# A change to a kernel

A Trainium2 kernel in Tile. Each change is traced through the code before it is run; then its result is given, and at the end why.

## The inputs

From the reference program:

~~~python
D_MODEL = 1024
BATCH = 1
SEQ = 1024
DEPTH = 2
GRID_W = 64
CTX_LEN = 256
N_EVEN = (DEPTH + 1) // 2
N_ODD = DEPTH // 2
EPS = 1e-6
ROPE_THETA = 10000.0
Q_BLOCK = 128
MOD_STD = 0.5
D_RNN = D_MODEL // 2
LRU_BLOCKS = 8
LRU_BS = D_RNN // LRU_BLOCKS
LRU_CONV_W = 4
LRU_PAD = (1, 2)
RG_C = 8.0
LRU_A_MIN = 0.9
LRU_A_MAX = 0.999
MLA_HEADS = 8
MLA_NOPE = 64
MLA_ROPE = 32
MLA_V = (D_MODEL - D_RNN) // MLA_HEADS
MLA_Q_RANK = 3 * D_MODEL // 8
MLA_KV_RANK = D_MODEL // 4
IN_AB = 2 * D_RNN + MLA_Q_RANK + MLA_KV_RANK + MLA_ROPE
DIFF_HEADS = 8
DIFF_DH = D_MODEL // (2 * DIFF_HEADS)
IN_C = 3 * D_MODEL
D_FF = 2816
FFN_CONV_W = 3
FFN_PAD = (1, 1)
kernel_name = 'hybrid_rglru_mla_diffattn_convffn_dit'
~~~

The reference program's inputs, by name, type and shape:

~~~text
x: float32 [1, 1024, 1024]
c: float32 [1, 1024]
ctx: float32 [1, 256, 1024]
c_ctx: float32 [1024]
w_mod: float32 [2, 1024, 6144]
b_mod: float32 [2, 6144]
g_norm1: float32 [2, 1024]
g_norm2: float32 [2, 1024]
w_in_ab: float32 [1, 1024, 1696]
lru_conv_w: float32 [1, 4, 512]
lru_conv_b: float32 [1, 512]
lru_gate_w: float32 [1, 2, 2, 8, 64, 64]
lru_gate_b: float32 [1, 2, 2, 512]
lru_lambda: float32 [1, 2, 512]
mla_g_q: float32 [1, 384]
mla_g_kv: float32 [1, 256]
mla_w_uq: float32 [1, 384, 768]
mla_w_ukv: float32 [1, 256, 1024]
mla_gq_nope: float32 [1, 64]
mla_gk_nope: float32 [1, 64]
mla_gq_rope: float32 [1, 32]
mla_gk_rope: float32 [1, 32]
w_out_ab: float32 [1, 1024, 1024]
w_in_c: float32 [1, 1024, 3072]
diff_gq: float32 [1, 64]
diff_gk: float32 [1, 64]
diff_lam: float32 [1, 4, 64]
diff_g_out: float32 [1, 128]
w_out_c: float32 [1, 1024, 1024]
ffn_w_up: float32 [2, 1024, 5632]
ffn_conv_w: float32 [2, 3, 2816]
ffn_conv_b: float32 [2, 2816]
ffn_w_down: float32 [2, 2816, 1024]
~~~

## The kernel

This version passes the check below. Parts that the changes do not touch are left out, as marked.

~~~python
import math
from contextlib import ExitStack
import numpy as np
import concourse.bass as bass
import concourse.bacc as bacc
import concourse.tile as tile
from concourse import mybir
from concourse.masks import make_identity
from concourse.bass_utils import run_bass_kernel_spmd
F32 = mybir.dt.float32
F32R = mybir.dt.float32r
AF = mybir.ActivationFunctionType
ALU = mybir.AluOpType
AX = mybir.AxisListType
MUL, ADD, SUB = ALU.mult, ALU.add, ALU.subtract
P = 128
D = 1024
KT = D // P
SEQ, CTX = 1024, 256
NTX, NTC = SEQ // P, CTX // P
NT = NTX + NTC
TOK = SEQ + CTX
EPS = 1e-6
DFF = 2816
NF = DFF // P
# ... lines 26 to 33 left out
for _name, _w in (
    ("c", 8), ("cc", 8), ("g1", 16), ("g2", 16), ("lcw", 16), ("lcb", 4),
    ("lgb", 16), ("lam", 8), ("gq", 3), ("gkv", 2), ("gqn", 1), ("gkn", 1),
    ("gout", 1), ("fcw", 2 * 3 * NF), ("fcb", 2 * NF),
# ... lines 38 to 41 left out
class K:
    def __init__(self, tc, io):
        self.tc, self.nc, self.io = tc, tc.nc, io
    def sb(self, stack, name, **kw):
        return stack.enter_context(self.tc.tile_pool(name=name, bufs=1, reuse_waits="tile", **kw))
    def ps(self, stack, name):
        return self.sb(stack, name, space=bass.MemoryType.PSUM)
    def round_to(self, eng, out, x):
        nc = self.nc
        if eng == "p":
            nc.gpsimd.tensor_scalar(out, x, 1.0, 1.0, op0=MUL, op1=MUL)
        elif eng == "a":
            nc.scalar.copy(out, x)
        else:
            nc.vector.tensor_copy(out, x)
# ... lines 57 to 63 stand in the diff
        pool = pool or self.W
        hi = pool.tile([P, 1024], F32R, tag="wh", bufs=bufs, name="wh")
        lo = pool.tile([P, 1024], F32R, tag="wl", bufs=bufs, name="wl")
        self.round_to(heng, hi[:, :n], raw[:, :n])
        self.rest(leng, lo[:, :n], raw[:, :n], hi[:, :n])
        return hi, lo
    def mm3(self, out, a, b, start, stop):
        mm = self.nc.tensor.matmul
        mm(out, a[0], b[0], start=start, stop=False)
        mm(out, a[1], b[0], start=False, stop=False)
        mm(out, a[0], b[1], start=False, stop=stop)
    def rstd(self, pool, ms, n, p=P):
# ... lines 76 to 81 left out
        nc.vector.tensor_scalar(t[:p, :n], t[:p, :n], -0.5, 1.5, op0=MUL, op1=ADD)
# ... lines 83 to 88 left out
    def mod_chunk_pe(self, l, ch):
        nc, io = self.nc, self.io
        ps = self.PS.tile([P, 2, 512], F32, tag="p2", bufs=4, name="modps")
        brow = self.S.tile([1, 512], F32, tag="brow", bufs=1, name="brow")
        nc.sync.dma_start(brow, io["b_mod"][l:l + 1, ch * 512:(ch + 1) * 512])
        for u in range(4):
            raw = self.W.tile([P, 1024], F32, tag="wr", bufs=3, name="wr")
            nc.sync.dma_start(raw, io["w_mod"][l, ch, u])
            for kk in range(2):
                nc.tensor.matmul(ps[0:2, 0, :], self.sc[:, 2 * u + kk, :], raw[:, kk * 512:(kk + 1) * 512],
# ... lines 99 to 111 left out
    def mod_chunk_dve(self, pool, l, ch, nctx):
        nc, io = self.nc, self.io
        acc = [pool.tile([P, 512], F32, tag=f"macc{c}", bufs=1, name="macc") for c in range(nctx)]
        for c in range(nctx):
            nc.gpsimd.memset(acc[c], 0.0)
            nc.sync.dma_start(acc[c][0:1, :], io["b_mod"][l:l + 1, ch * 512:(ch + 1) * 512])
        for u in range(4):
            raw = self.W.tile([P, 1024], F32, tag="wr", bufs=3, name="wr")
            nc.sync.dma_start(raw, io["w_mod"][l, ch, u])
            for kk in range(2):
                for c in range(nctx):
                    nc.vector.scalar_tensor_tensor(acc[c], raw[:, kk * 512:(kk + 1) * 512],
                                                   self.sc[:, 2 * u + kk, c:c + 1], acc[c], op0=MUL, op1=ADD)
        which = ch // 2
        ps = self.PS.tile([P, 2, 512], F32, tag="p2", bufs=4, name="modps")
# ... lines 127 to 137 left out
    def mod_finish(self, l, half, c):
        a = self.C.tile([P, 8], F32, tag=f"A{l}{half}{c}", name="A")
        b = self.C.tile([P, 8], F32, tag=f"B{l}{half}{c}", name="B")
        o = 24 * half
        self.nc.vector.scalar_tensor_tensor(a, self.mcol[l][:, o + 8:o + 16, c], 1.0,
                                            self.col("g1" if half == 0 else "g2", 8 * l, 8), op0=ADD, op1=MUL)
        self.nc.vector.tensor_copy(b, self.mcol[l][:, o:o + 8, c])
        return a, b
    def ga(self, pool, l, half, c, tag):
# ... lines 147 to 171 stand in the diff
        def t(nm):
            return S.tile([P, 8], F32, tag="lp_" + nm, name=nm)
        ng, e, z, z2, s = t("ng"), t("e"), t("z"), t("z2"), t("s")
        nc.vector.tensor_scalar(ng, lam, -1.0, None, op0=MUL)
        nc.vector.tensor_tensor(e, lam, ng, op=ALU.min)
        nc.scalar.activation(e, e, AF.Exp)
        nc.vector.tensor_scalar(z, e, 2.0, None, op0=ADD)
# ... lines 179 to 183 left out
        for k in range(n - 2, 0, -2):
            nc.vector.tensor_mul(s, s, z2)
            nc.vector.tensor_scalar(s, s, 1.0 / k, None, op0=ADD)
        nc.vector.tensor_mul(s, s, z)
        nc.vector.tensor_scalar(ng, ng, 0.0, None, op0=ALU.max)
        nc.vector.scalar_tensor_tensor(s, s, 2.0, ng, op0=MUL, op1=ADD)
# ... lines 190 to 193 left out
    def lru(self, L, f, xr, gel):
        nc = self.nc
        xc = L.tile([P, TOK], F32, tag="xc", name="xc")
        nc.vector.tensor_scalar(xc, xr, self.col("lcw", 4 * f + 1), self.col("lcb", f), op0=MUL, op1=ADD)
        for tap, sh in ((0, -1), (2, 1), (3, 2)):
            for s, e in ((0, SEQ), (SEQ, TOK)):
                o0, o1 = (s - sh, e) if sh < 0 else (s, e - sh)
                nc.vector.scalar_tensor_tensor(xc[:, o0:o1], xr[:, o0 + sh:o1 + sh], self.col("lcw", 4 * f + tap),
                                               xc[:, o0:o1], op0=MUL, op1=ADD)
        xh = L.tile([P, TOK], F32R, tag="xh", name="xh")
        xl = L.tile([P, TOK], F32R, tag="xl", name="xl")
        self.round_to("p", xh, xc)
        self.rest("v", xl, xc, xh)
        gh, gl = self.unit(self.io["gate_w"][f])
        H = []
        for d in range(2):
            gates = []
            for g in range(2):
                out = L.tile([P, TOK], F32, tag=f"gate{g}", bufs=2 if g == 0 else 1, name="gate")
                gs = slice((2 * d + g) * P, (2 * d + g + 1) * P)
                w = (gh[:, gs], gl[:, gs])
                pa = self.PS.tile([P, 2, 512], F32, tag="p2", bufs=4, name="gpa")
                pb = self.PS.tile([P, 2, 512], F32, tag="p2", bufs=4, name="gpb")
                for o, c0, n in ((pa[:, 0, :], 0, 512), (pa[:, 1, :], 512, 512), (pb[:, 0, :256], 1024, 256)):
                    self.mm3(o, w, (xh[:, c0:c0 + n], xl[:, c0:c0 + n]), True, True)
                b = self.col("lgb", (2 * d + g) * 4 + f)
                nc.scalar.activation(out[:, 0:SEQ], pa.rearrange("p a b -> p (a b)"), AF.Sigmoid, bias=b)
                nc.scalar.activation(out[:, SEQ:TOK], pb[:, 0, :256], AF.Sigmoid, bias=b)
# ... lines 222 to 224 left out
            a = L.tile([P, TOK], F32, tag="a", name="a")
# ... lines 226 to 229 left out
            nc.vector.scalar_tensor_tensor(r, a, 1.0, r, op0=ADD, op1=MUL)
            nc.vector.tensor_mul(i, i, r)
            h = L.tile([P, TOK], F32, tag=f"h{d}", name="h")
            if d == 0:
                nc.vector.tensor_tensor_scan(h[:, SEQ:], a[:, SEQ:], i[:, SEQ:], 0.0, MUL, ADD)
# ... lines 235 to 244 left out
    def rope(self, pool, src, Ct, St, dst, H, half, eng):
# ... lines 246 to 250 left out
        eng.tensor_tensor(A, src, Ct.unsqueeze(1).to_broadcast(bc), op=MUL)
        eng.tensor_tensor(B, src, St.unsqueeze(1).to_broadcast(bc), op=MUL)
        def hv(t, i):
            return t.rearrange("p h (x y n) -> p h x y n", x=2, y=2)[:, :, :, i, :]
        for x in range(2):
# ... lines 256 to 258 left out
            eng.tensor_tensor(ax(dst, 1), ax(A, 1), ax(B, 0), op=ADD)
    def evacT(self, hi, lo, ps, scale):
        nc = self.nc
        if scale is None:
            nc.scalar.copy(hi, ps)
            self.rest("v", lo, ps, hi)
        else:
            nc.scalar.activation(hi, ps, AF.Copy, scale=scale)
            nc.vector.scalar_tensor_tensor(lo, ps, scale, hi.bitcast(F32), op0=MUL, op1=SUB)
    def layer0_front(self):
        nc, io, tc = self.nc, self.io, self.tc
        with ExitStack() as st:
            U = self.sb(st, "u0")
            uh = U.tile([P, KT, TOK], F32R, name="uh")
            ul = U.tile([P, KT, TOK], F32R, name="ul")
            with ExitStack() as st2:
                F = self.sb(st2, "front0")
                for ch in (2, 3, 0, 1):
                    self.mod_chunk_pe(0, ch)
                AB = [self.mod_finish(0, 0, c) for c in range(2)]
                for t in range(NT):
                    xt = F.tile([P, D], F32, tag="x", bufs=3, name="x")
                    nc.scalar.dma_start(xt, self.h0(t))
                    self.normT(F, xt, AB[t >= NTX], uh, ul, t * P)
            self.lru_prep()
            with ExitStack() as st2:
                L = self.sb(st2, "lru")
                def proj(f):
                    w = self.unit(io["w_in_fm"][f])
                    pa = self.PS.tile([P, 2, 512], F32, tag="p2", bufs=4, name="xpa")
                    pb = self.PS.tile([P, 2, 512], F32, tag="p2", bufs=4, name="xpb")
                    for o, c0, n in ((pa[:, 0, :], 0, 512), (pa[:, 1, :], 512, 512), (pb[:, 0, :256], 1024, 256)):
                        for k in range(KT):
                            self.mm3(o, [x[:, k * P:(k + 1) * P] for x in w],
                                     (uh[:, k, c0:c0 + n], ul[:, k, c0:c0 + n]), k == 0, k == KT - 1)
                    return pa.rearrange("p a b -> p (a b)"), pb[:, 0, :256]
                for f in range(4):
                    pa, pb = proj(f)
                    xr = L.tile([P, TOK], F32, tag="xr", name="xr")
                    nc.scalar.copy(xr[:, :SEQ], pa)
                    nc.scalar.copy(xr[:, SEQ:], pb)
                    pa, pb = proj(4 + f)
                    gel = L.tile([P, TOK], F32, tag="gel", bufs=2, name="gel")
                    nc.scalar.activation(gel[:, :SEQ], pa, AF.Gelu_apprx_tanh)
                    nc.scalar.activation(gel[:, SEQ:], pb, AF.Gelu_apprx_tanh)
                    self.lru(L, f, xr, gel)
                for wname, c0, n, per in (("w_in_q", 0, 384, 2), ("w_in_kv", 384, 288, 3)):
                    us = []
                    for u in range((KT + per - 1) // per):
                        kn = min(per, KT - u * per)
                        us.append(self.unit(io[wname][u][:, :kn * n]))
                    for t in range(NT):
                        ps = self.PS.tile([P, 2, 512], F32, tag="p2", bufs=4, name="latp")
                        for k in range(KT):
                            w = us[k // per]
                            o = (k % per) * n
                            self.mm3(ps[:, 0, :n], (uh[:, k, t * P:(t + 1) * P], ul[:, k, t * P:(t + 1) * P]),
                                     [x[:, o:o + n] for x in w], k == 0, k == KT - 1)
                        lt = L.tile([P, 384], F32, tag="lat", bufs=2, name="lat")
                        nc.scalar.copy(lt[:, :n], ps[:, 0, :n])
                        nc.sync.dma_start(self.lat_d[t * P:(t + 1) * P, c0:c0 + n], lt[:, :n])
    def mla_up(self):
        nc, io = self.nc, self.io
        with ExitStack() as st:
            M = self.sb(st, "mla")
            uq = [self.unit(io["w_uq"][k]) for k in range(3)]
            ukv = [self.unit(io["w_ukv"][k]) for k in range(2)]
            qcol = M.tile([P, 1], F32, tag="qcol", name="qcol")
            nc.vector.tensor_scalar(qcol, self.col("gqn"), 96 ** -0.5, None, op0=MUL)
            tabs = {}
            cos = M.tile([P, NTX, 32], F32, tag="cos", name="cos")
            sin = M.tile([P, NTX, 32], F32, tag="sin", name="sin")
            nc.sync.dma_start(cos, io["rope_mla"][0])
            nc.sync.dma_start(sin, io["rope_mla"][1])
            for nm in ("mla_gq_rope", "mla_gk_rope"):
                g = M.tile([P, 32], F32, tag="g" + nm, name="g")
                nc.sync.dma_start(g, io[nm].to_broadcast([P, 32]))
                C = M.tile([P, NTX, 32], F32, tag="C" + nm, name="Ct")
                Sn = M.tile([P, NTX, 32], F32, tag="S" + nm, name="St")
                nc.vector.tensor_mul(C, cos, g.unsqueeze(1).to_broadcast([P, NTX, 32]))
                nc.vector.tensor_mul(Sn, sin, g.unsqueeze(1).to_broadcast([P, NTX, 32]))
                tabs[nm] = (g, C, Sn)
            def post(t, pv, nope_out, rope_in, r, nm, H, rope_out):
                g, C, Sn = tabs[nm]
                if t < NTX:
# ... lines 344 to 346 left out
            for t in range(NT):
                lat = M.tile([P, 672], F32, tag="lat", bufs=3, name="lat")
                nc.sync.dma_start(lat, self.lat_d[t * P:(t + 1) * P, :])
                sq = M.tile([P, 1024], F32, tag="sq", bufs=2, name="sq")
                ss = M.tile([P, 3], F32, tag="ss3", bufs=2, name="ss3")
                for j, (c0, n) in enumerate(((0, 384), (384, 256), (640, 32))):
                    nc.scalar.activation(sq[:, :n], lat[:, c0:c0 + n], AF.Square, accum_out=ss[:, j:j + 1])
                    nc.vector.tensor_scalar(ss[:, j:j + 1], ss[:, j:j + 1], 1.0 / n, EPS, op0=MUL, op1=ADD)
                r3 = self.rstd(M, ss, 3)
                for j, (c0, n) in enumerate(((0, 384), (384, 256), (640, 32))):
                    nc.vector.tensor_scalar(lat[:, c0:c0 + n], lat[:, c0:c0 + n], r3[:, j:j + 1], None, op0=MUL)
                ps = self.PS.tile([P, 2, 512], F32, tag="p2", bufs=4, name="latT")
                psv = ps.rearrange("p a (b c) -> p (a b) c", c=P)
# ... lines 360 to 362 left out
                for k in range(5):
                    g = self.col("gq", k) if k < 3 else self.col("gkv", k - 3)
                    nc.tensor.transpose(psv[:, k, :], lat[:, k * P:(k + 1) * P], self.ident)
                    nc.vector.tensor_scalar(lv[:, k, :], psv[:, k, :], g, None, op0=MUL)
                nc.scalar.copy(lh, lv)
                self.rest("v", ll, lv, lh)
                pq = self.PS.tile([P, 2, 512], F32, tag="p2", bufs=4, name="pq")
                for b in range(2):
                    for k in range(3):
                        self.mm3(pq[:, b, :384], (lh[:, k, :], ll[:, k, :]),
                                 [x[:, b * 384:(b + 1) * 384] for x in uq[k]], k == 0, k == 2)
                pk = self.PS.tile([P, 2, 512], F32, tag="p2", bufs=4, name="pk")
                for b in range(2):
                    for k in range(2):
                        self.mm3(pk[:, b, :], (lh[:, 3 + k, :], ll[:, 3 + k, :]),
                                 [x[:, b * 512:(b + 1) * 512] for x in ukv[k]], k == 0, k == 1)
                ms = M.tile([P, 24], F32, tag="ms", bufs=2, name="ms")
                s4 = sq[:, :768].rearrange("p (a b) -> p a b", a=2)
                nc.scalar.activation(s4, pq[:, :, :384], AF.Square)
# ... lines 382 to 386 left out
                nc.scalar.activation(sq2, kv4[:, :, 0:64], AF.Square)
                nc.vector.reduce_sum(ms[:, 16:24], sq2, axis=AX.X)
                nc.vector.tensor_scalar(ms[:, 0:8], ms[:, 0:8], 1.0 / 64, EPS, op0=MUL, op1=ADD)
                nc.vector.tensor_scalar(ms[:, 8:16], ms[:, 8:16], 1.0 / 32, EPS, op0=MUL, op1=ADD)
# ... lines 391 to 416 left out
    def headsT(self, M, x, scale, dst, t):
        nc = self.nc
        ps = self.PS.tile([P, 2, 512], F32, tag="p2", bufs=4, name="hT")
        psv = ps.rearrange("p a (b c) -> p (a b) c", c=P)
# ... lines 421 to 425 left out
    def mla_attn(self):
        nc, tc = self.nc, self.tc
        with ExitStack() as st:
            A = self.sb(st, "att0")
            PS = self.ps(st, "att0p")
# ... lines 431 to 439 left out
            def emit(op, p):
# ... lines 441 to 443 left out
                ncol = nk * P
# ... lines 445 to 454 left out
                if op == "o":
                    os = A.tile([P, 256], F32, tag="os", bufs=2, name="os")
                    nc.scalar.copy(os, X["po"][:, :256])
# ... lines 458 to 462 left out
                Y = units.setdefault((p, i), {})
                if op[0] == "S":
                    j = "abc".index(op[1])
                    c0 = 512 * j
                    n = min(512, ncol - c0)
                    if j == 0:
                        Y["S"] = PS.tile([P, 1536], F32, tag="S", bufs=2, name="S")
                    if n > 0:
                        b0 = k0 * P + c0
                        q, k = heads[h]["q"], heads[h]["k"]
                        self.mm3(Y["S"][:, c0:c0 + n], [q[:, x, t * P:(t + 1) * P] for x in range(2)],
                                 [k[:, x, b0:b0 + n] for x in range(2)], True, True)
                elif op[0] == "m":
                    Y["m"] = A.tile([P, 1], F32, tag="m", bufs=4, name="m")
                    nc.vector.tensor_reduce(Y["m"], Y["S"][:, :ncol], axis=AX.X, op=ALU.max, negate=True)
                elif op[0] == "e":
                    Y["p"] = A.tile([P, TOK], F32, tag="p", bufs=4, name="p")
                    Y["s"] = A.tile([P, 1], F32, tag="s", bufs=4, name="s")
                    nc.scalar.activation(Y["p"][:, :ncol], Y["S"][:, :ncol], AF.Exp, bias=Y["m"], accum_out=Y["s"])
# ... lines 482 to 484 left out
                elif op[0] == "n":
                    nc.gpsimd.tensor_scalar(Y["p"][:, :ncol], Y["p"][:, :ncol], Y["r"], 1.0, op0=MUL, op1=MUL)
                else:
# ... lines 488 to 491 left out
                    if op[0] == "T":
                        Y["T", g] = PS.tile([P, 512], F32, tag="tp", bufs=2, name="tp")
# ... lines 494 to 497 left out
                    if "wh" not in X:
                        X["wh"] = A.tile([P, NT, 256], F32R, tag="wh", bufs=2, name="wh")
                        X["wl"] = A.tile([P, NT, 256], F32R, tag="wl", bufs=2, name="wl")
                    src = Y["T", g][:, :n * P].rearrange("p (a b) -> p a b", b=P)
                    at = (slice(None), slice(4 * g, 4 * g + n), slice(i * P, (i + 1) * P))
                    if op[0] == "h":
                        nc.scalar.copy(X["wh"][at], src)
                    else:
                        self.rest("v", X["wl"][at], src, X["wh"][at])
# ... lines 507 to 509 left out
                self.pipeline(ORDER0, 40, 5, {1: "k", 2: "q", 3: "v"}, load, emit)
    def pipeline(self, order, npair, per, loads, load, emit):
        order = [(op, int(lag)) for op, lag in (x.split(":") for x in order.split())]
        for step in range(npair + max(lag for _, lag in order)):
            h, i = divmod(step, per)
            if i in loads and h + 1 < npair // per:
                load(h + 1, loads[i])
# ... lines 517 to 587 stand in the diff
                    for f in range(f0, f0 + gn):
                        wa = self.unit(io["ffn_up"][l, f])
                        wg = self.unit(io["ffn_up"][l, NF + f])
                        pg = self.PS.tile([P, 2, 512], F32, tag="p2", bufs=4, name="pg")
                        pa = self.PS.tile([P, 2, 512], F32, tag="p2", bufs=4, name="pa")
                        pcs = {}
                        for ps, w, n in ((pg, wg, ncol), (pa, wa, ntok)):
                            pcs[id(ps)] = pieces(n)
# ... lines 596 to 602 stand in the diff
                        where = []
                        for s0, sn, left, right in segs:
                            if left:
                                nc.vector.tensor_copy(g[:, o - 1:o], keep[:, f:f + 1])
                            else:
                                nc.vector.memset(g[:, o - 1:o], 0.0)
                            where.append((o, src, sn))
                            take = sn + (1 if right else 0)
                            for b, (c0, m) in enumerate(pieces(ncol)):
                                lo, hi = max(c0, src), min(c0 + m, src + take)
                                if lo < hi:
                                    nc.scalar.copy(g[:, o + lo - src:o + hi - src], pg[:, b, lo - c0:hi - c0])
# ... lines 615 to 617 left out
                            src += sn
                        if not halo:
                            nc.vector.memset(g[:, o - 1:o], 0.0)
                        gc = F.tile([P, 644], F32, tag="gc", bufs=2, name="gc")
                        cw = [self.col("fcw", (l * 3 + j) * NF + f) for j in range(3)]
                        m = tot - 2
                        nc.vector.tensor_scalar(gc[:, 1:1 + m], g[:, 1:1 + m], cw[1], self.col("fcb", l * NF + f),
                                                op0=MUL, op1=ADD)
# ... lines 626 to 633 stand in the diff
                                lo, hi = max(c0, src), min(c0 + m, src + sn)
                                if lo < hi:
                                    nc.vector.tensor_mul(hv[:, lo:hi], gc[:, o + lo - src:o + hi - src],
                                                         pa[:, b, lo - c0:hi - c0])
# ... lines 638 to 651 stand in the diff
                            nc.sync.dma_start(dst(t0), hts[i])
# ... lines 653 to 660 stand in the diff
            U = self.sb(st, "u1")
            uh = U.tile([P, KT, TOK], F32R, name="uh")
            ul = U.tile([P, KT, TOK], F32R, name="ul")
# ... lines 664 to 670 stand in the diff
            with ExitStack() as st2:
                M = self.sb(st2, "proj1")
                tabs = {}
                cos = M.tile([P, NTX, 64], F32, tag="cos", name="cos")
                sin = M.tile([P, NTX, 64], F32, tag="sin", name="sin")
                def table(nm):
                    nc.sync.dma_start(cos, io["rope_diff"][0])
                    nc.sync.dma_start(sin, io["rope_diff"][1])
                    g = M.tile([P, 64], F32, tag="g", name="g")
                    nc.sync.dma_start(g, io[nm].to_broadcast([P, 64]))
                    if nm == "diff_gq":
                        nc.vector.tensor_scalar(g, g, 64 ** -0.5, None, op0=MUL)
                    gb = g.unsqueeze(1).to_broadcast([P, NTX, 64])
                    nc.vector.tensor_mul(cos, cos, gb)
                    nc.vector.tensor_mul(sin, sin, gb)
                    return g
                for blk in (4, 5, 2, 3, 0, 1):
                    if blk == 2:
                        g = table("diff_gk")
                    if blk == 0:
                        cos = M.tile([P, NTX, 64], F32, tag="cos", name="cos")
                        sin = M.tile([P, NTX, 64], F32, tag="sin", name="sin")
                        g = table("diff_gq")
                    us = [self.unit(io["w_in_c"][blk, u]) for u in range(4)]
                    for t in range(NT if blk >= 2 else NTX):
                        ps = self.PS.tile([P, 2, 512], F32, tag="p2", bufs=4, name="pj")
                        for k in range(KT):
                            o = (k % 2) * 512
                            self.mm3(ps[:, 0, :], (uh[:, k, t * P:(t + 1) * P], ul[:, k, t * P:(t + 1) * P]),
                                     [x[:, o:o + 512] for x in us[k // 2]], k == 0, k == KT - 1)
                        row = slice(t * P, (t + 1) * P)
                        half = slice((blk % 2) * 512, (blk % 2 + 1) * 512)
                        if blk >= 4:
                            vst = M.tile([P, 512], F32, tag="vst", bufs=2, name="vst")
                            nc.scalar.copy(vst, ps[:, 0, :])
                            nc.sync.dma_start(self.dv_d[row, half], vst)
                            continue
                        sq = M.tile([P, 8, 64], F32, tag="sq", bufs=1, name="sq")
                        p3 = ps[:, 0, :].rearrange("p (h d) -> p h d", d=64)
                        nc.scalar.activation(sq, p3, AF.Square)
                        ms = M.tile([P, 8], F32, tag="ms", bufs=2, name="ms")
                        nc.vector.reduce_sum(ms, sq, axis=AX.X)
                        nc.vector.tensor_scalar(ms, ms, 1.0 / 64, EPS, op0=MUL, op1=ADD)
# ... lines 714 to 717 left out
                        if t < NTX:
# ... lines 719 to 726 left out
                        hs = slice(4 * (blk % 2), 4 * (blk % 2) + 4)
                        for x in range(2):
                            for m in range(2):
                                dst = self.dk_d[:, hs, x, m, row] if blk >= 2 else self.dq_d[x, :, hs, m, row]
                                nc.sync.dma_start(dst, o[64 * m:64 * m + 64, x].bitcast(F32))
    def lam_prep(self):
        nc, S = self.nc, self.S
        raw = self.W.tile([P, 1024], F32, tag="wr", bufs=3, name="lv")
        nc.sync.dma_start(raw[:, 0:256], self.io["diff_lam"].to_broadcast([P, 256]))
        lv = raw[:, 0:256].rearrange("p (a b) -> p a b", b=64)
        pr = raw[:, 256:384].rearrange("p (a b) -> p a b", b=64)
# ... lines 738 to 743 left out
        nc.vector.tensor_scalar(self.nlam, self.nlam, -LAM_INIT, None, op0=ADD)
        self.gout = self.C.tile([P, 1], F32, tag="gouts", name="gouts")
        nc.vector.tensor_scalar(self.gout, self.col("gout"), 1.0 - LAM_INIT, None, op0=MUL)
    def diff_attn(self):
        nc, tc = self.nc, self.tc
        with ExitStack() as st:
            A = self.sb(st, "att1")
            PS = self.ps(st, "att1p")
            s0 = A.tile([P, 8, NTX], F32, tag="s0", name="s0")
            heads, units = {}, {}
            def load(h, what):
                H = heads.setdefault(h, {})
                if what == "k":
                    H["k"] = A.tile([P, 2, 2, TOK], F32R, tag="k", bufs=2, name="k")
# ... lines 758 to 765 left out
            def emit(op, p):
# ... lines 767 to 769 left out
                Y = units.setdefault((p, i), {})
                if op[0] == "S":
                    m, j = int(op[1]), "abc".index(op[2])
                    c0, n = 512 * j, min(512, TOK - 512 * j)
# ... lines 774 to 778 left out
                elif op[0] == "m":
                    m = int(op[1])
                    Y["m", m] = A.tile([P, 1], F32, tag=f"m{m}", bufs=4, name="m")
                    nc.vector.tensor_reduce(Y["m", m], Y["S", m][:, :TOK], axis=AX.X, op=ALU.max, negate=True)
                elif op[0] == "e":
                    m = int(op[1])
                    Y["p", m] = A.tile([P, TOK], F32, tag=f"p{m}", bufs=4 - m, name="p")
                    if m:
                        Y["s"] = A.tile([P, 1], F32, tag="s", bufs=4, name="s")
                    nc.scalar.activation(Y["p", m], Y["S", m][:, :TOK], AF.Exp, bias=Y["m", m],
                                         accum_out=Y["s"] if m else s0[:, h, t:t + 1])
# ... lines 790 to 796 left out
                elif op[:2] == "pb":
                    nc.gpsimd.tensor_tensor(Y["p", 0], Y["p", 0], Y["p", 1], op=ADD)
                elif op[0] == "T":
                    g = int(op[1])
                    Y["T", g] = PS.tile([P, 512], F32, tag="tp", bufs=2, name="tp")
                    for k in range(min(4, NT - 4 * g)):
                        nc.tensor.transpose(Y["T", g][:, k * P:(k + 1) * P],
                                            Y["p", 0][:, (4 * g + k) * P:(4 * g + k + 1) * P], self.ident)
                elif op[0] == "h":
                    g = int(op[1])
                    n = min(4, NT - 4 * g)
                    if "w" not in Y:
                        Y["w"] = A.tile([P, TOK], F32, tag="w", bufs=4, name="w")
                    c = slice(4 * g * P, (4 * g + n) * P)
                    nc.scalar.copy(Y["w"][:, c], Y["T", g][:, :n * P])
                elif op[0] == "V":
                    j = int(op[1])
                    if j == 0:
                        Y["po"] = PS.tile([P, 512], F32, tag="tp", bufs=2, name="po")
                    for k in range(5 * j, 5 * j + 5):
                        nc.tensor.matmul(Y["po"][:, :P], Y["w"][:, k * P:(k + 1) * P], heads[h]["v"][:, k, :],
                                         start=(k == 0), stop=(k == NT - 1))
                else:
                    os = A.tile([P, P], F32, tag="os", bufs=2, name="os")
                    nc.scalar.copy(os, Y["po"][:, :P])
# ... lines 822 to 828 left out
    def yT1(self, O, t):
        nc = self.nc
        o = O.tile([P, 8, P], F32, tag="yr", bufs=2, name="yr")
        nc.sync.dma_start(o, self.do_d[t * P:(t + 1) * P, :].rearrange("p (h d) -> p h d", d=P))
        sq = O.tile([P, 8, P], F32, tag="ysq", bufs=1, name="ysq")
        nc.scalar.activation(sq, o, AF.Square)
        ms = O.tile([P, 8], F32, tag="yms", bufs=2, name="yms")
        nc.vector.reduce_sum(ms, sq, axis=AX.X)
        nc.vector.scalar_tensor_tensor(ms, ms, 1.0 / P, self.es0[:, t, :], op0=MUL, op1=ADD)
        r = self.rstd(O, ms, 8)
        nc.vector.tensor_mul(o, o, r.unsqueeze(2).to_broadcast([P, 8, P]))
        ps = self.PS.tile([P, 2, 512], F32, tag="p2", bufs=4, name="otp")
        psv = ps.rearrange("p a (b c) -> p (a b) c", c=P)
        for k in range(KT):
            nc.tensor.transpose(psv[:, k, :], o[:, k, :], self.ident)
# ... lines 844 to 850 stand in the diff
            self.C = self.sb(st, "const")
            self.S = self.sb(st, "small")
            self.W = self.sb(st, "weights")
# ... lines 854 to 862 stand in the diff
            self.ident = C.tile([P, P], F32, name="ident")
            make_identity(nc, self.ident)
            self.ones = C.tile([P, 2], F32, name="ones")
            nc.vector.memset(self.ones, 1.0)
            self.mhalf = C.tile([P, 16], F32, name="mhalf")
            nc.vector.memset(self.mhalf, -0.5)
            self.cols = C.tile([P, NCOL], F32, name="cols")
            nc.sync.dma_start(self.cols, io["cols"])
            self.mcol = [C.tile([P, 48, 2], F32, tag=f"mcol{l}", name="mcol") for l in range(2)]
            self.es0 = C.tile([P, NTX, 8], F32, name="es0")
            self.sc = C.tile([P, KT, 2], F32, name="sc")
            for c, nm in enumerate(("c", "cc")):
                v = self.col(nm, 0, 8)
# ... lines 876 to 882 stand in the diff
                self.layer0_front()
                if stop > 1:
                    self.mla_up()
            if stop <= 1:
                return
# ... lines 888 to 904 stand in the diff
    def colv(v):
        return np.asarray(v).reshape(-1, P).T
    f = np.float32
    o = {"x": c(i["x"][0]), "ctx": c(i["ctx"][0]), "b_mod": c(i["b_mod"])}
    wm = i["w_mod"].reshape(2, 4, 2, P, 12, 512)
    o["w_mod"] = c(wm.transpose(0, 4, 1, 3, 2, 5).reshape(2, 12, 4, P, 1024))
    w = i["w_in_ab"][0].reshape(KT, P, -1)
    o["w_in_fm"] = c(w[:, :, :1024].reshape(KT, P, 8, P).transpose(2, 1, 0, 3).reshape(8, P, 1024))
# ... lines 913 to 921 left out
    o["w_ukv"] = c(i["mla_w_ukv"][0].reshape(2, P, 1024))
    o["w_out_ab"] = c(i["w_out_ab"][0])
    o["w_out_c"] = c(i["w_out_c"][0])
    o["w_in_c"] = c(i["w_in_c"][0].reshape(4, 2, P, 6, 512).transpose(3, 0, 2, 1, 4).reshape(6, 4, P, 1024))
    o["ffn_up"] = c(i["ffn_w_up"].reshape(2, KT, P, 2 * NF, P).transpose(0, 3, 2, 1, 4).reshape(2, 2 * NF, P, 1024))
    o["ffn_down"] = c(i["ffn_w_down"])
# ... lines 928 to 940 left out
    rows = SEQ // 64
    row = np.repeat(np.arange(rows, dtype=f), 64)
    cl = np.tile(np.arange(64, dtype=f), rows)
    for nm, rot in (("rope_mla", 32), ("rope_diff", 64)):
# ... lines 945 to 949 left out
        o[nm] = c(tab.reshape(2, NTX, P, rot).transpose(0, 2, 1, 3))
    return o
def kernel(**inputs):
    arrays = layout({k: np.asarray(v) for k, v in inputs.items()})
    nc = bacc.Bacc("TRN2", target_bir_lowering=False, num_devices=1)
    io = {k: nc.dram_tensor(k, v.shape, F32, kind="ExternalInput").ap() for k, v in arrays.items()}
    io["out"] = nc.dram_tensor("out_0_dram", (1, SEQ, D), F32, kind="ExternalOutput").ap()
    with tile.TileContext(nc, schedule_with_timeline_sim=True) as tc:
        K(tc, io).build()
    r = run_bass_kernel_spmd(nc, [arrays], core_ids=[0])
    return r.results[0]["out_0_dram"]
~~~

## The check

Each version is built for the chip and then run in the instruction-level simulator with its race detector on. The run must end, and the outputs must be finite and agree with the reference within bounds. A version can fail by a data race, a semaphore race, a deadlock, NaN or inf, wrong values, a read of memory that it has not written, or a refusal by the build. The simulator fills memory that was never written with NaN and refuses most reads of bytes that still belong to an earlier tile. Tile gives a tile its slot at its first write; tiles of one tag take their slots in the order in which the code first writes them, while other ready work may be reordered; a deadlock over slots is found when the kernel is built.

## Change 1, to the kernel above

~~~diff
--- before.py
+++ after.py
@@ -57,7 +57,7 @@
     def rest(self, eng, out, x, hi):
         e = self.nc.gpsimd if eng == "p" else self.nc.vector
         e.tensor_tensor(out, x, hi.bitcast(F32), op=SUB)
-    def unit(self, src, pool=None, bufs=5, heng="p", leng="v"):
+    def unit(self, src, pool=None, bufs=4, heng="p", leng="v"):
         n = src.shape[-1]
         raw = self.W.tile([P, 1024], F32, tag="wr", bufs=3, name="wr")
         self.nc.sync.dma_start(raw[:, :n], src)
@@ -147,25 +147,27 @@
         t = pool.tile([P, D], F32, tag=tag, name="ga")
         self.nc.sync.dma_start(t, self.garow[l, half, c].to_broadcast([P, D]))
         return t
-    def normT(self, pool, xt, AB, uh, ul, c0, n=P, inplace=True, bufs=(1, 2)):
+    def normV(self, pool, xt, AB, v, n=P, out=None):
         nc = self.nc
         A, B = AB
-        xn = pool.tile([P, D], F32, tag="xn", bufs=bufs[0], name="xn")
+        xn = xt if out is None else out
+        ps = self.PS.tile([P, 2, 512], F32, tag="p2", bufs=4, name="ntp")
+        psv = ps.rearrange("p a (b c) -> p (a b) c", c=P)
         ss = pool.tile([P, 1], F32, tag="ss", bufs=4, name="ss")
-        nc.scalar.activation(xn[:n], xt[:n], AF.Square, accum_out=ss[:n])
+        nc.scalar.activation(ps.rearrange("p a b -> p (a b)")[:n], xt[:n], AF.Square, accum_out=ss[:n])
         nc.vector.tensor_scalar(ss[:n], ss[:n], 1.0 / D, EPS, op0=MUL, op1=ADD)
         r = self.rstd(pool, ss[:n], 1, p=n)
-        if inplace:
-            xn = xt
         nc.vector.tensor_scalar(xn[:n], xt[:n], r, None, op0=MUL)
-        ps = self.PS.tile([P, 2, 512], F32, tag="p2", bufs=4, name="ntp")
-        psv = ps.rearrange("p a (b c) -> p (a b) c", c=P)
-        v = pool.tile([P, KT, P], F32, tag="v", bufs=bufs[1], name="v")
         for k in range(KT):
             nc.tensor.transpose(psv[:, k, :n], xn[:n, k * P:(k + 1) * P], self.ident[:n, :n])
             nc.vector.tensor_scalar(v[:, k, :n], psv[:, k, :n], A[:, k:k + 1], B[:, k:k + 1], op0=MUL, op1=ADD)
-        nc.scalar.copy(uh[:, :, c0:c0 + n], v[:, :, :n])
-        self.rest("v", ul[:, :, c0:c0 + n], v[:, :, :n], uh[:, :, c0:c0 + n])
+    def normT(self, pool, xt, AB, uh, ul, c0):
+        v = pool.tile([P, KT, P], F32, tag="v", bufs=2, name="v")
+        self.normV(pool, xt, AB, v)
+        self.split(v, uh[:, :, c0:c0 + P], ul[:, :, c0:c0 + P])
+    def split(self, x, hi, lo):
+        self.nc.scalar.copy(hi, x)
+        self.rest("v", lo, x, hi)
     def lru_prep(self):
         nc, S = self.nc, self.S
         lam = self.col("lam", 0, 8)
@@ -517,71 +519,73 @@
             for op, lag in order:
                 if 0 <= step - lag < npair:
                     emit(op, step - lag)
-    def out_proj(self, l, w_name, tiles, get_yT):
+    def out_proj(self, l, w_name, tiles, get_yT, ntok):
         nc, io = self.nc, self.io
         with ExitStack() as st:
             O = self.sb(st, f"out{l}")
-            us = [self.unit(io[w_name][k * P:(k + 1) * P, :], pool=None if k < 5 else O, bufs=5 if k < 5 else 3)
-                  for k in range(KT)]
+            us = [self.unit(io[w_name][k * P:(k + 1) * P, :], pool=None if k < 4 else O) for k in range(KT)]
             gas = [self.ga(O, l, 0, c, f"ga{c}") for c in range(2 if l == 0 else 1)]
             for t in tiles:
-                yh, yl = get_yT(O, t)
+                y = get_yT(O, t)
                 xt = O.tile([P, D], F32, tag="x", bufs=2, name="x")
                 nc.sync.dma_start(xt, (self.h0 if l == 0 else self.h1)(t))
                 ps = self.PS.tile([P, 2, 512], F32, tag="p2", bufs=4, name="ops")
                 for b in range(2):
                     for k in range(KT):
-                        self.mm3(ps[:, b, :], (yh[:, k, :], yl[:, k, :]),
-                                 [x[:, b * 512:(b + 1) * 512] for x in us[k]], k == 0, k == KT - 1)
+                        self.mm3(ps[:, b, :], y[k], [x[:, b * 512:(b + 1) * 512] for x in us[k]], k == 0, k == KT - 1)
                 tmp = O.tile([P, D], F32, tag="tmp", bufs=2, name="tmp")
                 nc.vector.tensor_mul(tmp, ps.rearrange("p a b -> p (a b)"), gas[t >= NTX])
                 nc.gpsimd.tensor_tensor(tmp, tmp, xt, op=ADD)
-                nc.sync.dma_start(self.hm_d[t * P:(t + 1) * P, :], tmp)
+                nc.sync.dma_start(self.hm_d[t], tmp)
+                n = min(P, ntok + 2 - t * P)
+                if n > 0:
+                    xn = O.tile([P, D], F32, tag="xn", bufs=2, name="xn")
+                    self.normV(O, tmp, self.AB2[0], self.vT[:, :, t * P:t * P + n], n, xn)
     def yT0(self, O, t):
         nc = self.nc
         c = slice(t * P, (t + 1) * P)
-        raw = O.tile([P, KT, P], F32, tag="yr", bufs=2, name="yr")
-        nc.sync.dma_start(raw[:, 0:4, :], self.y_d.rearrange("k p t -> p k t")[:, :, c])
+        raw = [O.tile([P, 4, P], F32, tag=f"yr{j}", bufs=2, name="yr") for j in range(2)]
+        nc.sync.dma_start(raw[0], self.y_d.rearrange("k p t -> p k t")[:, :, c])
         part = O.tile([P, 2, 4, P], F32, tag="yp", bufs=2, name="yp")
         nc.sync.dma_start(part, self.yb_d.rearrange("j p s k t -> (j p) s k t")[:, :, :, c])
-        nc.gpsimd.tensor_tensor(raw[:, 4:8, :], part[:, 0], part[:, 1], op=ADD)
-        h = O.tile([P, KT, P], F32R, tag="yh", bufs=2, name="yh")
-        l = O.tile([P, KT, P], F32R, tag="yl", bufs=2, name="yl")
-        nc.scalar.copy(h, raw)
-        self.rest("v", l, raw, h)
-        return h, l
-    def ffn(self, l, chunks, dst, mod_fn=None):
+        nc.gpsimd.tensor_tensor(raw[1], part[:, 0], part[:, 1], op=ADD)
+        y = []
+        for j in range(2):
+            h = O.tile([P, 4, P], F32R, tag=f"yh{j}", bufs=2, name="yh")
+            l = O.tile([P, 4, P], F32R, tag=f"yl{j}", bufs=2, name="yl")
+            self.split(raw[j], h, l)
+            y += [(h[:, k, :], l[:, k, :]) for k in range(4)]
+        return y
+    def ffn(self, l, chunks, dst, mod_fn=None, after=None):
         nc, io = self.nc, self.io
         with ExitStack() as st:
             F = self.sb(st, f"ffn{l}")
-            AB = [self.mod_finish(l, 1, c) for c in range(2 if l == 0 else 1)]
+            AB = self.AB2
             gas = [self.ga(F, l, 1, c, f"ga{c}") for c in range(2 if l == 0 else 1)]
             keep = F.tile([P, NF], F32, tag="keep", name="keep")
             mods = list(mod_fn or [])
-            for segs in chunks:
+            todo = []
+            for ci, segs in enumerate(chunks):
                 ntok = sum(s[1] for s in segs)
                 halo = any(s[3] for s in segs)
                 ncol = ntok + (2 if halo else 0)
-                uh = F.tile([P, KT, 642], F32R, tag="uh", name="uh")
-                ul = F.tile([P, KT, 642], F32R, tag="ul", name="ul")
+                uh = [F.tile([P, 642], F32R, tag=f"uh{k}", name="uh") for k in range(KT)]
+                ul = [F.tile([P, 642], F32R, tag=f"ul{k}", name="ul") for k in range(KT)]
+                for k in range(KT):
+                    self.split(self.vT[:, k, :ncol], uh[k][:, :ncol], ul[k][:, :ncol])
                 toks = [s[0] + i for s in segs for i in range(0, s[1], P)]
                 hts = []
-                for i, t0 in enumerate(toks):
+                for t0 in toks:
                     ht = F.tile([P, D], F32, tag="ht", bufs=5, name="ht")
-                    nc.sync.dma_start(ht, self.hm_d[t0:t0 + P, :])
+                    nc.sync.dma_start(ht, self.hm_d[t0 // P])
                     hts.append(ht)
-                    self.normT(F, ht, AB[t0 >= SEQ], uh, ul, i * P, inplace=False, bufs=(2, 1))
-                if halo:
-                    h2 = F.tile([P, D], F32, tag="xn", bufs=2, name="hx")
-                    t0 = segs[0][0] + segs[0][1]
-                    nc.sync.dma_start(h2[0:2, :], self.hm_d[t0:t0 + 2, :])
-                    self.normT(F, h2, AB[0], uh, ul, ntok, n=2, bufs=(2, 1))
+                todo = after(F, ci) if after else []
                 def pieces(n):
                     if n <= 512:
                         return [(0, n)]
                     a = (n // 2 + 1) // 2 * 2
                     return [(0, a), (a, n - a)]
-                groups = [3, 3, 3, 3, 3, 3, 2, 2]
+                groups = [2] * (NF // 2)
                 f0 = 0
                 for gi, gn in enumerate(groups):
                     hs = []
@@ -596,7 +600,7 @@
                             for b, (c0, m) in enumerate(pieces(n)):
                                 for k in range(KT):
                                     self.mm3(ps[:, b, :m], [x[:, k * P:(k + 1) * P] for x in w],
-                                             (uh[:, k, c0:c0 + m], ul[:, k, c0:c0 + m]), k == 0, k == KT - 1)
+                                             (uh[k][:, c0:c0 + m], ul[k][:, c0:c0 + m]), k == 0, k == KT - 1)
                         g = F.tile([P, 644], F32, tag="g", bufs=2, name="g")
                         tot = ntok + len(segs) + 1
                         o, src = 1, 0
@@ -626,8 +630,8 @@
                         nc.vector.scalar_tensor_tensor(gc[:, 1:1 + m], g[:, 0:m], cw[0], gc[:, 1:1 + m], op0=MUL, op1=ADD)
                         nc.vector.scalar_tensor_tensor(gc[:, 1:1 + m], g[:, 2:2 + m], cw[2], gc[:, 1:1 + m], op0=MUL, op1=ADD)
                         nc.scalar.activation(gc[:, 1:1 + m], gc[:, 1:1 + m], AF.Gelu_apprx_tanh)
-                        hh = F.tile([P, 640], F32R, tag="hh", bufs=5, name="hh")
-                        hl = F.tile([P, 640], F32R, tag="hl", bufs=5, name="hl")
+                        hh = F.tile([P, 640], F32R, tag="hh", bufs=4, name="hh")
+                        hl = F.tile([P, 640], F32R, tag="hl", bufs=4, name="hl")
                         hv = F.tile([P, 640], F32, tag="hv", bufs=1, name="hv")
                         for o, src, sn in where:
                             for b, (c0, m) in enumerate(pieces(ntok)):
@@ -638,14 +642,14 @@
                         nc.scalar.copy(hh[:, :ntok], hv[:, :ntok])
                         self.rest("v", hl[:, :ntok], hv[:, :ntok], hh[:, :ntok])
                         hs.append((hh, hl))
-                    us = [self.unit(io["ffn_down"][l, f * P:(f + 1) * P, :], pool=F, bufs=3) for f in range(f0, f0 + gn)]
+                    us = [self.unit(io["ffn_down"][l, f * P:(f + 1) * P, :], pool=F, bufs=2) for f in range(f0, f0 + gn)]
                     for i, t0 in enumerate(toks):
                         ps = self.PS.tile([P, 2, 512], F32, tag="p2", bufs=4, name="dps")
                         for b in range(2):
                             for k in range(gn):
                                 self.mm3(ps[:, b, :], [x[:, i * P:(i + 1) * P] for x in hs[k]],
                                          [x[:, b * 512:(b + 1) * 512] for x in us[k]], k == 0, k == gn - 1)
-                        tmp = F.tile([P, D], F32, tag="xn", bufs=2, name="dtmp")
+                        tmp = F.tile([P, D], F32, tag="dtmp", bufs=2, name="dtmp")
                         nc.vector.tensor_mul(tmp, ps.rearrange("p a b -> p (a b)"), gas[t0 >= SEQ])
                         nc.gpsimd.tensor_tensor(hts[i], hts[i], tmp, op=ADD)
                         if gi == len(groups) - 1:
@@ -653,8 +657,10 @@
                     f0 += gn
                     if mods:
                         mods.pop(0)(F)
-            while mods:
-                mods.pop(0)(F)
+                    if todo and gi >= 4:
+                        todo.pop(0)()
+                while todo:
+                    todo.pop(0)()
     def layer1_front(self):
         nc, io = self.nc, self.io
         with ExitStack() as st:
@@ -664,7 +670,11 @@
             AB = [self.mod_finish(1, 0, c) for c in range(2)]
             with ExitStack() as st2:
                 F = self.sb(st2, "front1")
-                for t in range(NT):
+                for t in range(5):
+                    v = F.tile([P, KT, P], F32, tag="v", bufs=2, name="v")
+                    nc.sync.dma_start(v, self.v1_d[t])
+                    self.split(v, uh[:, :, t * P:(t + 1) * P], ul[:, :, t * P:(t + 1) * P])
+                for t in range(5, NT):
                     xt = F.tile([P, D], F32, tag="x", bufs=3, name="x")
                     nc.scalar.dma_start(xt, self.h1(t))
                     self.normT(F, xt, AB[t >= NTX], uh, ul, t * P)
@@ -844,7 +854,7 @@
         h = O.tile([P, KT, P], F32R, tag="yh", bufs=2, name="yh")
         l = O.tile([P, KT, P], F32R, tag="yl", bufs=2, name="yl")
         self.evacT(h, l, psv, self.gout)
-        return h, l
+        return [(h[:, k, :], l[:, k, :]) for k in range(KT)]
     def build(self, stop=99):
         nc, tc, io = self.nc, self.tc, self.io
         with ExitStack() as st:
@@ -854,9 +864,12 @@
             DR = self.sb(st, "scratch", space=bass.MemoryType.DRAM)
             for nm, shape in (("lat_d", (TOK, 672)), ("q_d", (96, 2, 8, TOK)), ("k_d", (96, 2, 8, TOK)),
                               ("v_d", (TOK, 8, P)), ("yb_d", (2, 64, 2, 4, TOK)),
-                              ("y_d", (4, P, TOK)), ("hm_d", (TOK, D)), ("h1_d", (TOK, D)),
+                              ("y_d", (4, P, TOK)),
                               ("dq_d", (2, 64, 8, 2, SEQ)), ("dk_d", (64, 8, 2, 2, TOK)), ("dv_d", (TOK, 1024)), ("do_d", (SEQ, 1024))):
                 setattr(self, nm, DR.tile(list(shape), F32, tag=nm, name=nm))
+            self.hm_d = [DR.tile([P, D], F32, tag=f"hm{t}", name="hm") for t in range(NT)]
+            self.h1_d = [DR.tile([P, D], F32, tag=f"h1{t}", name="h1") for t in range(NT)]
+            self.v1_d = [DR.tile([P, KT, P], F32, tag=f"v1{t}", name="v1") for t in range(5)]
             self.garow = {(l, h, c): DR.tile([1, D], F32, tag=f"ga{l}{h}{c}", name=f"ga{l}{h}{c}")
                           for l in range(2) for h in range(2) for c in range(2)}
             C = self.C
@@ -876,7 +889,7 @@
                 nc.scalar.activation(self.sc[:, :, c], v, AF.Sigmoid)
                 nc.vector.tensor_mul(self.sc[:, :, c], self.sc[:, :, c], v)
             self.h0 = lambda t: io["x"][t * P:(t + 1) * P, :] if t < NTX else io["ctx"][(t - NTX) * P:(t - NTX + 1) * P, :]
-            self.h1 = lambda t: self.h1_d[t * P:(t + 1) * P, :]
+            self.h1 = lambda t: self.h1_d[t]
             out = io["out"]
             with ExitStack() as s2:
                 self.PS = self.ps(s2, "psA")
@@ -888,17 +901,37 @@
             self.mla_attn()
             with ExitStack() as s2:
                 self.PS = self.ps(s2, "psB")
-                self.out_proj(0, "w_out_ab", range(NT), self.yT0)
+                self.vT = self.sb(s2, "vT0").tile([P, KT, 642], F32, name="vT")
+                self.AB2 = [self.mod_finish(0, 1, c) for c in range(2)]
+                self.out_proj(0, "w_out_ab", range(NT), self.yT0, 640)
                 mods = [(lambda F, ch=ch: self.mod_chunk_dve(F, 1, ch, 2 if ch < 4 else 1)) for ch in range(12)]
+                def after(F, ci):
+                    if ci == 0:
+                        return [lambda i=i: self.norm_next(F, self.hm_d[5 + i], self.AB2[i >= 3], i) for i in range(5)]
+                    AB = self.mod_finish(1, 0, 0)
+                    def norm1(i):
+                        self.norm_next(F, self.h1_d[i], AB, i)
+                        nc.sync.dma_start(self.v1_d[i], self.vT[:, :, i * P:(i + 1) * P])
+                    return [lambda i=i: norm1(i) for i in range(5)]
                 self.ffn(0, [[(0, 640, 0, 1)], [(640, 384, 1, 0), (1024, 256, 0, 0)]],
-                         lambda t0: self.h1_d[t0:t0 + P, :], mods)
+                         lambda t0: self.h1_d[t0 // P], mods, after)
+            with ExitStack() as s2:
+                self.PS = self.ps(s2, "psL")
                 self.lam_prep()
                 self.layer1_front()
             self.diff_attn()
             with ExitStack() as s2:
                 self.PS = self.ps(s2, "psC")
-                self.out_proj(1, "w_out_c", range(NTX), self.yT1)
-                self.ffn(1, [[(0, 512, 0, 1)], [(512, 512, 1, 0)]], lambda t0: out[0, t0:t0 + P, :])
+                self.vT = self.sb(s2, "vT1").tile([P, KT, 514], F32, name="vT")
+                self.AB2 = [self.mod_finish(1, 1, 0)]
+                self.out_proj(1, "w_out_c", range(NTX), self.yT1, 512)
+                def after(F, ci):
+                    return [lambda i=i: self.norm_next(F, self.hm_d[4 + i], self.AB2[0], i) for i in range(4)] if ci == 0 else []
+                self.ffn(1, [[(0, 512, 0, 1)], [(512, 512, 1, 0)]], lambda t0: out[0, t0:t0 + P, :], None, after)
+    def norm_next(self, F, src, AB, i):
+        x = F.tile([P, D], F32, tag="x2", bufs=1, name="x2")
+        self.nc.sync.dma_start(x, src)
+        self.normV(F, x, AB, self.vT[:, :, i * P:(i + 1) * P])
 def layout(i):
     def c(a):
         return np.ascontiguousarray(a)
~~~

### Trace

1. The diff, hunk by hunk.
 - `unit`: default `bufs=5` becomes `bufs=4`; tags `wh` and `wl`, normally in pool W.
 - `normT` is divided into `normV` (the Square goes to a PSUM `p2` tile, result into `v`), `normT` and `split`; the `xn` tile leaves the front passes.
 - `out_proj`: units k<4 in W, k>=4 in O; `y[k]` pairs; `hm_d[t]`; new `xn` and a norm into `self.vT`.
 - `yT0`: tags `yr0/1`, `yh0/1`, `yl0/1`.
 - `ffn`: `AB2`, eight `uh{k}`/`ul{k}` tiles split from `vT`, `after` callbacks in `todo`, groups of 2, `hh`/`hl` 4, down units `bufs=2`, tag `dtmp`.
 - `layer1_front`: five tiles loaded from `v1_d`.
 - `yT1`: returns a list of pairs.
 - `build`: per-tile DRAM lists `hm_d`, `h1_d`, `v1_d`; `vT0`, `vT1`, a `psL` pool, `norm_next`.

2. `unit` with four slots. How many units from W does each caller hold at once?
 - `proj(f)` holds one, and `lru` one through `gate_w`.
 - The latent loop `("w_in_q", 0, 384, 2)` makes (8+1)//2 = 4 units; `w_in_kv` with per=3 makes 3. Each set fits four slots, and the second set waits for uses that precede it.
 - `layer1_front` holds `range(4)`: 4.
 - `out_proj` holds 4 in W and 4 in O, default four slots each.
 - `ffn` up holds two; down holds two in F with `bufs=2`.
 - `mla_up` is not in the diff: `uq = [self.unit(io["w_uq"][k]) for k in range(3)]` and `ukv = [self.unit(io["w_ukv"][k]) for k in range(2)]`. Neither passes a pool or `bufs`, so 3+2 = 5 tiles of tag `wh` go to W with `bufs=4`.

3. Are all five live together? Inside `for t in range(NT)`, each t runs `self.mm3(pq[:, b, :384], ..., uq[k], ...)` for k in 0..2, then `self.mm3(pk[:, b, :], ..., ukv[k], ...)` for k in 0..1. At t=0, `uq[0]`, `uq[1]`, `uq[2]` and `ukv[0]` hold the four slots. `ukv[1]` is the fifth and needs a slot that one of them releases. `uq[0]` is last read at t=9, and so are the other three.

4. Can t=9 be reached without `ukv[1]`? At t=0, `pk` is first written by the k=0 product with `ukv[0]`, then needs k=1, that is `ukv[1]`. Its group cannot finish, so its readers (`nc.scalar.activation(sq2, kv4[:, :, 0:64], AF.Square)` among what follows `pk`) cannot run, and `pk` keeps its `p2` slot. Suppose other work is moved ahead: each later t takes a further `p2` slot for its own `pk`, and `p2` has `bufs=4`. Tiles of one tag are first written in code order, so after `pk` of t=0..3 no slot is left for `latT` of t=4. `pq` at t=4 to 9 therefore never runs, and `uq[0]` is never released. The cycle is: `ukv[1]` waits for the release of a W slot; that release waits for the t=9 products; those wait for `p2` slots; those wait for `pk` at t=0, which waits for `ukv[1]`. With the old value of 5 the five units fitted exactly. Does another visible call widen the tag? The old `out_proj` passed `bufs=5`; its new form passes none, and no other printed W caller passes `bufs`. The cycle stands.

5. `normV`: is a Square into PSUM legal? The output is fp32, 1024 columns over two banks, from ScalarE. The Trainium skill's PSUM page lets ScalarE write 4-byte dtypes. The written squares are then overwritten by the transposes, and Tile orders accesses of two engines to one bank. For n=2 the output is `[:2]`, `self.ident[:2,:2]` matches, and `v[:, k, :2]` is written. This closes.

6. `vT` in layer 0. `n = min(P, 642 - t*128)` gives 128 for t=0..4, 2 for t=5, negative from t=6. Columns 0..641 are all written before the chunk 0 `split` reads `:642`. In layer 1, 514 gives 128 for t=0..3 and 2 at t=4. Chunk 1 reads `:640`, written by five `norm_next` calls on `hm_d[5..9]` with `AB2[i >= 3]`, so tokens 1024 on get the context pair. In layer 1 four calls fill `:512` from `hm_d[4..7]`. The overwrites come after the chunk 0 splits in code, so Tile orders them.

7. Callbacks. There are 11 groups; `gi >= 4` gives 7 chances for 5 items, and `while todo` drains any rest. The 12 `mods` meet 22 groups, so dropping `while mods` loses nothing. At the start of chunk 1, chunks 0..10 of layer 1's modulation have been issued; `mod_finish(1, 0, 0)` reads columns 0 to 15, from ch 0..3. `norm1(i)` reads `h1_d[0..4]`, stored by chunk 0's last group, and writes `v1_d[i]` for `layer1_front`. Tag `A100` is taken again in `layer1_front`, after the last `norm1` use. These close.

8. Moved `mod_finish(0, 1, c)`: does its source exist before `out_proj`? Neither the old `out_proj` nor `yT0` makes modulation chunks, and the old `ffn` called it at once, so layer 0's columns come earlier. This closes.

9. `out_proj` lists: `yT0` gives 4+4 pairs and `yT1` gives KT pairs; `y[k]` fits both. Down units: `gn` is 2 with two slots; `hs` holds 2 of 4. SBUF totals cannot be formed from the printed lines.

10. Only steps 2 to 4 leave a fault, and it is met on every schedule because five units with overlapping lives are given four slots. It sits in `mla_up`, before any of the new norm code, and the slot cycle is found as the kernel is built. The forecast is a deadlock, from the `bufs=4` default against the untouched five units of `uq` and `ukv`.

Verdict before the run: it deadlocks (chance of passing: 3 in 100).

### Result

The version deadlocked.

~~~text
DeadlockException: Deadlock detected!
Tile brow_3813 (needed by I-3814, InstDMACopy from kernel.py::93) is waiting for a slot of tag 'brow' (without tag= or offset=, a tile's tag is its name) of pool 'small' (bufs=1); all of that tag's slots are held by brow_3789.
Tile wh_2314 (needed by I-2316, InstTensorScalarPtr from kernel.py::52) is waiting for a slot of tag 'wh' (without tag= or offset=, a tile's tag is its name) of pool 'weights' (bufs=4); all of that tag's slots are held by wh_2290, wh_2296, wh_2302, wh_2308.
Tile wr_3799 (needed by I-3800, InstDMACopy from kernel.py::96) is waiting for a slot of tag 'wr' (without tag= or offset=, a tile's tag is its name) of pool 'weights' (bufs=3); all of that tag's slots are held by wr_2312, wr_3791, wr_3795.
Tile lat_2928 (needed by I-2929, InstDMACopy from kernel.py::351) is waiting for a slot of tag 'lat' (without tag= or offset=, a tile's tag is its name) of pool 'mla' (bufs=3); all of that tag's slots are held by lat_2484, lat_2632, lat_2780.
Tile sq_2782 (needed by I-2784, InstActivation from kernel.py::355) is waiting for a slot of tag 'sq' (without tag= or offset=, a tile's tag is its name) of pool 'mla' (bufs=2); all of that tag's slots are held by sq_2486, sq_2634.
Tile ss3_2783 (needed by I-2784, InstActivation from kernel.py::355) is waiting for a slot of tag 'ss3' (without tag= or offset=, a tile's tag is its name) of pool 'mla' (bufs=2); all of that tag's slots are held by ss3_2487, ss3_2635.
If the tiles on a line above must be live at the same time, raise bufs= for their tag or give some of them another tag.
  line 990, in kernel: with tile.TileContext(nc, schedule_with_timeline_sim=True) as tc:
~~~

## Trying a fix

Steps 2 to 4 found it: `wh_2314`, likely `ukv[1]`, waits on the four 'weights' slots held by 2290, 2296, 2302 and 2308. The block shows earlier than step 4's `p2`: `sq_2782` waits on `sq_2486` and `sq_2634`. One unit needs a slot outside W.

~~~diff
--- before.py
+++ after.py
@@ -325,5 +325,5 @@
             M = self.sb(st, "mla")
             uq = [self.unit(io["w_uq"][k]) for k in range(3)]
-            ukv = [self.unit(io["w_ukv"][k]) for k in range(2)]
+            ukv = [self.unit(io["w_ukv"][0]), self.unit(io["w_ukv"][1], pool=M, bufs=1)]
             qcol = M.tile([P, 1], F32, tag="qcol", name="qcol")
             nc.vector.tensor_scalar(qcol, self.col("gqn"), 96 ** -0.5, None, op0=MUL)
~~~

Four units stay in W and `ukv[1]` gets its own `wh` and `wl` in M, so `pk` at t=0 can finish. M grows by 8 KiB per partition, just what `bufs=4` took from W, so the space total in `mla_up` is unchanged. The risk lies behind it: `ffn` in layer 0 needs about 197 KiB for W, `vT` and its own tiles, leaving about 11 KiB of 208 for 'const' and 'small', and the new norm code has not yet run. Chance of passing: 84 in 100.

The patched version passed the check.

The build and the check confirm that `ukv[1]` in M ends the slot wait; the patched version was not run on a chip. The patch cures the fault and adds no order. It gives back the 8 KiB per partition saved during `mla_up`. "One unit needs a slot outside W" is too strong: `bufs=5` for `wh` and `wl` in W would also give the fifth slot, but undoes that line, and whether it still fits in SBUF was not tried. The 197 KiB estimate is not proven by the pass.

## Why change 1 failed

Tiles that are live together need as many slots as there are tiles; the rule follows from the loop over t in `mla_up` and from the order in which tiles of one tag are first written. Before the change the default of 5 in `unit` protected these lines without their naming it. Both `wh` and `wl` need the fifth slot. The build stops here.

On a chip. The build stops while the instructions are being ordered, so no program exists and nothing reaches a chip.

The trace in hindsight. Steps 2 to 4 reached the real cause. Step 4 is false in its side route: "each later t takes a further `p2` slot for its own `pk`", ending at `latT` of t=4. The message shows t=3 already stopped at `sq` and t=4 at `lat`, and lists no `p2` wait; the `sq` tiles are likely held for readers of `pk`. The cycle holds without that route. Step 10 is false in "before any of the new norm code": `layer0_front`, which runs before `mla_up`, already calls `normT` and through it `normV`. Step 5 says that the squares are overwritten by the transposes; for n=2 the transposes write only two columns of each 128, so the other squares stay, and nothing reads them. The recounted numbers stand: 4 and 3 latent units, 7 chances, 22 groups. Step 4 leaned on left-out lines for `kv4` being a view of `pk`, and step 8 inferred unseen modulation calls. The patched version keeps the norm and `vT` changes, and its pass shows that they satisfy the checker.

To carry over. When a default `bufs` in a shared allocation helper is lowered, list every caller that relies on the default, including those outside the diff, and count the tiles each keeps live through its loop against the new number.
